# A change to a kernel

A Trainium2 kernel in Tile. Each change is traced through the code before it is run; then its result is given, and at the end why.

## The inputs

From the reference program:

~~~python
D_MODEL = 1024
BATCH = 1
SEQ = 512
DEPTH = 2
N_MIXERS = 2
HEAD_DIM = 64
V_DIM = 2 * HEAD_DIM
N_HEADS = D_MODEL // V_DIM
QK_WIDTH = N_HEADS * 2 * HEAD_DIM
V_WIDTH = N_HEADS * V_DIM
ROT_DIM = HEAD_DIM // 4
ROPE_THETA = 500000.0
Q_BLOCK = 128
CONV_WIDTH = 3
CONV_DIM = D_MODEL
D_FF = 4 * D_MODEL
EPS = 1e-6
N_ATTN = (DEPTH + 1) // 2
N_CONV = DEPTH // 2
kernel_name = "hybrid_diffattn_shortconv_sandwich"
_drawn_inputs = setup_inputs
def setup_inputs(seed: int = 0) -> dict:
    key = jax.random.key(seed)
    ks = jax.random.split(key, 20)
    f32 = jnp.float32
    D = D_MODEL
    def nrm(k, shape, scale):
        return jax.random.normal(k, shape, f32) * scale
    return {
        "x": nrm(ks[0], (BATCH, SEQ, D), 1.0),
        "attn_w_qkv": nrm(ks[1], (N_ATTN, D, 2 * QK_WIDTH + V_WIDTH), D ** -0.5),
        "attn_w_o": nrm(ks[2], (N_ATTN, V_WIDTH, D), V_WIDTH ** -0.5),
        "attn_lambda_q1": nrm(ks[3], (N_ATTN, HEAD_DIM), 0.1),
        "attn_lambda_k1": nrm(ks[4], (N_ATTN, HEAD_DIM), 0.1),
        "attn_lambda_q2": nrm(ks[5], (N_ATTN, HEAD_DIM), 0.1),
        "attn_lambda_k2": nrm(ks[6], (N_ATTN, HEAD_DIM), 0.1),
        "attn_subln_g": 1.0 + nrm(ks[7], (N_ATTN, V_DIM), 0.02),
        "conv_w_in": nrm(ks[8], (N_CONV, D, 3 * CONV_DIM), D ** -0.5),
        "conv_w": nrm(ks[9], (N_CONV, CONV_WIDTH, CONV_DIM), CONV_WIDTH ** -0.5),
        "conv_w_out": nrm(ks[10], (N_CONV, CONV_DIM, D), CONV_DIM ** -0.5),
        "mlp_w_up": nrm(ks[11], (DEPTH, D, D_FF), D ** -0.5),
        "mlp_w_down": nrm(ks[12], (DEPTH, D_FF, D), D_FF ** -0.5),
        "norm_mixer_pre": 1.0 + nrm(ks[13], (DEPTH, D), 0.02),
        "norm_mixer_post": 1.0 + nrm(ks[14], (DEPTH, D), 0.02),
        "norm_mlp_pre": 1.0 + nrm(ks[15], (DEPTH, D), 0.02),
        "norm_mlp_post": 1.0 + nrm(ks[16], (DEPTH, D), 0.02),
    }
def setup_inputs(seed=0):
    import zlib
    import numpy as np
    out = dict(_drawn_inputs(seed))
    spreads = {}
    factors = {'attn_lambda_q2': 64.0,
     'attn_subln_g': 7.956,
     'norm_mlp_pre': 2.735,
     'norm_mlp_post': 3.34,
     'norm_mixer_post': 2.91}
    for name, (base, spread) in spreads.items():
        noise = np.random.default_rng([zlib.crc32(name.encode()), seed]).standard_normal(out[name].shape)
        drawn = base * np.exp(spread * noise) if base else spread * noise
        out[name] = __import__('jax').numpy.asarray(drawn.astype(out[name].dtype))
    for name, factor in factors.items():
        out[name] = (out[name] * factor).astype(out[name].dtype)
    return out
~~~

## The kernel

This version passes the check below.

~~~python
from contextlib import ExitStack
import numpy as np
import concourse.bass as bass
import concourse.tile as tile
from concourse import mybir
from concourse.masks import make_causal_mask, make_identity
from concourse._compat import with_exitstack
F32 = mybir.dt.float32
F32R = mybir.dt.float32r
AF = mybir.ActivationFunctionType
ALU = mybir.AluOpType
AX = mybir.AxisListType
P = 128
T = 512
NB = T // P
D = 1024
KT = D // P
FF = 4 * D
FT = FF // P
H = 8
HD = 64
EPS = 1e-6
LAMBDA_INIT = 0.8 - 0.6 * 1.0
DOWN_GROUPS = (4, 4, 4, 4, 4, 4, 2, 6)
MASKED = -3.0e38
SLOTS = 9
RAWS = 3
@with_exitstack
def trunk(ctx: ExitStack, tc: tile.TileContext, x, xT, w_qk, w_v, w_o, w_in, w_out,
          w_up, w_down, rows, cols, lam4, rope, out):
    nc = tc.nc
    PE, ACT, DVE, POOL = nc.tensor, nc.scalar, nc.vector, nc.gpsimd
    const = ctx.enter_context(tc.tile_pool(name="const", bufs=1))
    wp = ctx.enter_context(tc.tile_pool(name="wp", bufs=SLOTS))
    up_ = ctx.enter_context(tc.tile_pool(name="u", bufs=9))
    st = ctx.enter_context(tc.tile_pool(name="st", bufs=4))
    ps = ctx.enter_context(tc.tile_pool(name="ps", bufs=1, space=bass.MemoryType.PSUM))
    banks = {i: ps.tile([P, 512], F32, name=f"bank{i}") for i in (0, 1, 6, 7)}
    joined = ExitStack()
    ps2 = joined.enter_context(tc.tile_pool(name="ps2", bufs=1, space=bass.MemoryType.PSUM))
    pairs = [ps2.tile([P, 2, 512], F32, name=f"pair{i}") for i in range(2)]
    banks.update({2 + i: pairs[i // 2][:, i % 2, :] for i in range(4)})
    ALL = slice(None)
    def small(name, n=1):
        return st.tile([P, n], F32, tag=f"st{n}", name=name, bufs=12)
    def part(pair, *idx):
        return pair[0][idx], pair[1][idx]
    def mm3(o, a, b, start, stop):
        PE.matmul(o, lhsT=a[0], rhs=b[0], start=start, stop=False)
        PE.matmul(o, lhsT=a[0], rhs=b[1], start=False, stop=False)
        PE.matmul(o, lhsT=a[1], rhs=b[0], start=False, stop=stop)
    def rsqrt(r, ms, eps):
        DVE.tensor_scalar(r, ms, eps, None, op0=ALU.add)
        POOL.tensor_tensor(r, r, mhalf[:, :ms.shape[-1]], op=ALU.pow)
        return r
    due = []
    def after(n, fn):
        due.append([n, fn])
    def step(fn):
        fn()
        for d in due:
            d[0] -= 1
        while due and min(d[0] for d in due) <= 0:
            k = min(range(len(due)), key=lambda i: due[i][0])
            due.pop(k)[1]()
    starts = [sum(DOWN_GROUPS[:g]) for g in range(len(DOWN_GROUPS))]
    group = [list(range(s, s + n)) for s, n in zip(starts, DOWN_GROUPS)]
    conv_order = [8, 16, 0, 9, 17, 1] + [r * KT + ct for ct in range(2, KT) for r in (1, 2, 0)]
    order = [("v", k, w_v[k]) for k in range(KT)]
    order += [(n, h, w_qk[2 * h + i]) for h in range(H) for i, n in enumerate("qk")]
    order += [("wo", k, w_o[k]) for k in range(KT)]
    def mlp_order(l):
        o = [(f"up{l}", i, w_up[l, i]) for i in group[0]]
        for g in range(len(group)):
            if g + 1 < len(group):
                o += [(f"up{l}", i, w_up[l, i]) for i in group[g + 1]]
            o += [(f"dn{l}", i, w_down[l, i]) for i in group[g]]
        return o
    order += mlp_order(0)
    order += [("ci", i, w_in[i]) for i in conv_order]
    order += [("wc", k, w_out[k]) for k in range(KT)]
    order += mlp_order(1)
    place = {(n, i): j for j, (n, i, _) in enumerate(order)}
    raws, units, xts = [], [], []
    n_done = [0]
    def issue():
        while len(raws) < min(len(order), len(units) + RAWS):
            n, i, src = order[len(raws)]
            if n == "v":
                xt = t512(ap, f"xt_{i}", "a", RAWS)
                nc.sync.dma_start(xt, xT[i])
                xts.append(xt)
            raw = wp.tile([P, 1024], F32, tag="raw", name=f"raw_{n}_{i}", bufs=RAWS)
            for s in pieces(len(raws) == 0):
                nc.sync.dma_start(raw[:, s], src[:, s])
            raws.append(raw)
    def pieces(cut):
        return (slice(0, 512), slice(512, 1024)) if cut else (slice(0, 1024),)
    def split_to(j):
        for j_ in range(len(units), min(j + 1, len(order), n_done[0] + SLOTS)):
            n, i, _ = order[j_]
            raw = raws[j_]
            if n == "v":
                split_xT(i)
            hi = wp.tile([P, 1024], F32R, tag="whi", name=f"hi_{n}_{i}")
            lo = wp.tile([P, 1024], F32R, tag="wlo", name=f"lo_{n}_{i}")
            for s in pieces(j_ < 2 or n in "qk"):
                (DVE.tensor_copy if j_ < 1 else ACT.copy)(hi[:, s], raw[:, s])
                DVE.tensor_tensor(lo[:, s], raw[:, s], hi[:, s].bitcast(F32), op=ALU.subtract)
            units.append((hi, lo))
            issue()
    def use(n, i, lead=3):
        j = place[n, i]
        split_to(j + lead)
        assert j < len(units), (n, i)
        return units[j]
    def done(n, i):
        assert place[n, i] == n_done[0], (n, i)
        n_done[0] += 1
    def u_tile(name):
        return (up_.tile([P, T], F32R, tag="u_hi", name=f"{name}_hi"),
                up_.tile([P, T], F32R, tag="u_lo", name=f"{name}_lo"))
    hT = (const.tile([P, KT, T], F32R, name="hT_hi"), const.tile([P, KT, T], F32R, name="hT_lo"))
    acc = const.tile([P, NB, D], F32, name="acc")
    col = const.tile([P, 33], F32, name="col")
    nc.sync.dma_start(col, cols)
    g_pre = col[:, 0:8]
    w_conv = col[:, 9:33].rearrange("p (k c) -> p k c", k=3)
    def split_xT(kt):
        hi, lo, g = hT[0][:, kt, :], hT[1][:, kt, :], g_pre[:, kt:kt + 1]
        ACT.activation(hi, xts[kt], AF.Copy, scale=g)
        DVE.scalar_tensor_tensor(lo, xts[kt], g, hi.bitcast(F32), op0=ALU.mult, op1=ALU.subtract)
    attn = ExitStack()
    ap = attn.enter_context(tc.tile_pool(name="attn", bufs=2))
    ropes = ap.tile([P, 2, 2, T], F32, name="ropes", bufs=1)
    def t512(pool, name, tag, bufs):
        return pool.tile([P, 512], F32, tag=tag, name=name, bufs=bufs)
    issue()
    ident = const.tile([P, P], F32, name="ident")
    make_identity(nc, ident)
    mask = const.tile([P, P], F32, name="mask")
    make_causal_mask(nc, mask, MASKED)
    mhalf = const.tile([P, 4], F32, name="mhalf")
    POOL.memset(mhalf, -0.5)
    ones = const.tile([P, P], F32, name="ones")
    POOL.memset(ones, 1.0)
    g_sub = const.tile([P, 1], F32, name="g_sub")
    DVE.tensor_scalar(g_sub, col[:, 8:9], (1.0 - LAMBDA_INIT) * P ** 0.5, None, op0=ALU.mult)
    ss0 = small("ss0", 4)
    for kt in range(KT):
        w = use("v", kt, lead=1)
        last = kt == KT - 1
        def one(b, n, ai, bi):
            PE.matmul(banks[2 * b + n], lhsT=hT[ai][:, kt, b * P:(b + 1) * P], rhs=w[bi][:, n * 512:(n + 1) * 512],
                      start=kt == 0 and ai + bi == 0, stop=last and ai == 1)
        passes = [(0, 0), (0, 1), (1, 0)]
        if last:
            for b in range(NB):
                for n in range(2):
                    for a in passes:
                        one(b, n, *a)
        else:
            for a in passes:
                for n in range(2):
                    for b in range(NB):
                        one(b, n, *a)
        done("v", kt)
        if kt in (2, 3, 4, 5):
            b = kt - 2
            xb = ap.tile([P, D], F32, tag="p", name=f"xb_{b}")
            nc.sync.dma_start(xb, x[b * P:(b + 1) * P, :])
            after(1, lambda b=b, xb=xb: ACT.activation(xb, xb, AF.Square, scale=D ** -0.5, accum_out=ss0[:, b:b + 1]))
        step(lambda: None)
    for i in range(2):
        nc.sync.dma_start(ropes[:, i], rope)
    r0 = rsqrt(small("r0", 4), ss0, EPS)
    dg = t512(ap, "dg", "c", 2)
    for b in range(NB):
        POOL.tensor_scalar(dg[:, b * P:(b + 1) * P], ident, r0[:, b:b + 1], None, op0=ALU.mult)
    v_sb = acc
    for b in range(NB):
        for n in range(2):
            o = v_sb[:, b, n * 512:(n + 1) * 512]
            if n == 0:
                ACT.activation(o, banks[2 * b + n], AF.Copy, scale=r0[:, b:b + 1])
            else:
                DVE.tensor_scalar(o, banks[2 * b + n], r0[:, b:b + 1], None, op0=ALU.mult)
    def rope_tables():
        r_ps = banks[7]
        for b in range(NB):
            PE.matmul(r_ps[:, b * P:(b + 1) * P], lhsT=ones, rhs=dg[:, b * P:(b + 1) * P], start=True, stop=True)
        for i, sc in enumerate((HD ** -0.5, 1.0)):
            for j in range(2):
                DVE.scalar_tensor_tensor(ropes[:, i, j], r_ps, sc, ropes[:, i, j], op0=ALU.mult, op1=ALU.mult)
    l4 = ap.tile([P, 4, HD], F32, tag="a", name="l4", bufs=3)
    nc.sync.dma_start(l4, lam4.partition_broadcast(P))
    lp = ap.tile([P, 2, HD], F32, tag="aT", name="lp", bufs=2)
    DVE.tensor_tensor(lp, l4[:, 0:4:2, :], l4[:, 1:4:2, :], op=ALU.mult)
    ls = small("ls", 2)
    DVE.tensor_reduce(ls, lp, axis=AX.X, op=ALU.add)
    le = small("le", 2)
    ACT.activation(le, ls, AF.Exp)
    neg_lam = const.tile([P, 1], F32, name="neg_lam")
    DVE.tensor_tensor(neg_lam, le[:, 1:2], le[:, 0:1], op=ALU.subtract)
    DVE.tensor_scalar(neg_lam, neg_lam, -LAMBDA_INIT, None, op0=ALU.add)
    swap = [(j + 8) % 16 if j < 16 else j for j in range(32)]
    qk, oT = {}, {}
    def rotate(i, which, h, p):
        sw = t512(ap, f"sw_{which}{h}", "c", 2)
        DVE.stream_shuffle(sw, p, swap)
        t1 = t512(ap, f"t1_{which}{h}", "d", 2)
        DVE.tensor_tensor(t1, p, ropes[:, i, 0], op=ALU.mult)
        POOL.tensor_tensor(sw, sw, ropes[:, i, 1], op=ALU.mult)
        POOL.tensor_tensor(t1, t1, sw, op=ALU.add)
        hi = ap.tile([P, T], F32R, tag=f"{which}hi", name=f"{which}hi_{h}")
        lo = ap.tile([P, T], F32R, tag=f"{which}lo", name=f"{which}lo_{h}")
        qk[which, h] = hi, lo
        def split():
            ACT.copy(hi, t1)
            DVE.tensor_tensor(lo, t1, hi.bitcast(F32), op=ALU.subtract)
        after(6, split)
    def projections():
        for h in range(H):
            for i, which in enumerate("qk"):
                w = use(which, h, lead=1)
                p = banks[i]
                for kt in range(KT):
                    yield lambda: mm3(p, part(w, ALL, slice(kt * P, (kt + 1) * P)), part(hT, ALL, kt),
                                      kt == 0, kt == KT - 1)
                done(which, h)
                rotate(i, which, h, p)
    def out_projection(name, tiles, ends, runs):
        last = {b: max(r for r, run in enumerate(runs) if run[0] == b) for b in range(NB)}
        left = {k: NB for k in range(KT)}
        for r, (b, bk, ks) in enumerate(runs):
            o = banks[bk], banks[bk + 1]
            for k in ks:
                while k not in tiles or (due and name == "wo" and k == KT - 1):
                    yield lambda: None
                w = use(name, k, lead=2)
                for n in range(2):
                    yield lambda: mm3(o[n], part(tiles[k], ALL, slice(b * P, (b + 1) * P)),
                                      part(w, ALL, slice(n * 512, (n + 1) * 512)), k == 0, k == KT - 1)
                left[k] -= 1
                if left[k] == 0:
                    done(name, k)
            if last[b] == r:
                ends(b, o)
    def wo_end(b, o):
        block_end(f"wo{b}", b, o, norm_rows[0], norm_rows[1], 12)
    def fillers():
        yield from projections()
        yield from out_projection("wo", oT, wo_end, [
            (0, 0, range(6)), (1, 4, range(6)), (0, 0, (6,)), (1, 4, (6,)), (2, 2, range(4)), (0, 0, (7,)),
            (2, 2, (4, 5)), (1, 4, (7,)), (2, 2, (6, 7)), (3, 0, range(KT))])
    unit = {}
    def at(u, stage):
        if 0 <= u < H * NB:
            stage(u)
    def stage_scores(u):
        h, i = divmod(u, NB)
        q, k = qk["q", h], qk["k", h]
        w = (i + 1) * P
        s = pairs[u % 2] if u < 31 else pairs[0]
        for a, b_ in ((0, 0), (0, 1), (1, 0)):
            for c in range(2):
                cr = slice(c * HD, (c + 1) * HD)
                PE.matmul(s[:, c, :max(w, 256)], lhsT=q[a][cr, i * P:(i + 1) * P], rhs=k[b_][cr, :max(w, 256)],
                          start=a + b_ == 0, stop=a == 1)
        nm = small(f"nm_{u}", 2)
        sums = small(f"sums_{u}", 2)
        p = ap.tile([P, 2, T], F32, tag="p", name=f"p_{u}")
        dgl = s[:, :, i * P:w]
        DVE.tensor_tensor(dgl, dgl, mask.unsqueeze(1).broadcast_to([P, 2, P]), op=ALU.add)
        DVE.tensor_reduce(nm, s[:, :, :w], axis=AX.X, op=ALU.max, negate=True)
        unit[u] = s, nm, p, sums
    def stage_exp(u):
        w = (u % NB + 1) * P
        s, nm, p, sums = unit[u]
        for c in range(2):
            ACT.activation(p[:, c, :w], s[:, c, :w], AF.Exp, bias=nm[:, c:c + 1], accum_out=sums[:, c:c + 1])
        unit[u] = p, sums
    def stage_mix(u):
        h, i = divmod(u, NB)
        w = (i + 1) * P
        p, sums = unit[u]
        if i == 0:
            unit["rc", h] = ap.tile([P, 2, NB], F32, tag="rc", name=f"rc_{h}")
            unit["r1", h] = unit["rc", h][:, 0, :]
            unit["ss", h] = ap.tile([P, NB], F32, tag="ss", name=f"ss_{h}")
            unit["f", h] = ap.tile([P, NB], F32, tag="f", name=f"f_{h}")
        rho, rc = small(f"rho_{u}"), unit["rc", h][:, :, i]
        DVE.reciprocal(rc, sums)
        DVE.tensor_scalar(rho, sums[:, 0:1], rc[:, 1:2], neg_lam, op0=ALU.mult, op1=ALU.mult)
        a = t512(ap, f"a_{u}", "a", 3)
        DVE.scalar_tensor_tensor(a[:, :w], p[:, 1, :w], rho, p[:, 0, :w], op0=ALU.mult, op1=ALU.add)
        unit[u] = a
    def stage_turn(u):
        w = (u % NB + 1) * P
        a, t = unit[u], banks[7]
        for j in range(u % NB + 1):
            PE.transpose(t[:, j * P:(j + 1) * P], a[:, j * P:(j + 1) * P], ident)
        aT = t512(ap, f"aT_{u}", "aT", 2)
        ACT.copy(aT[:, :w], t[:, :w])
        unit[u] = aT
    def stage_values(u):
        h, i = divmod(u, NB)
        aT, o = unit.pop(u), banks[6][:, i * P:(i + 1) * P]
        for j in range(i + 1):
            PE.matmul(o, lhsT=aT[:, j * P:(j + 1) * P], rhs=v_sb[:, j, h * P:(h + 1) * P],
                      start=j == 0, stop=j == i)
        sq = ap.tile([P, P], F32, tag="sq", name=f"sq_{u}", bufs=1)
        ACT.activation(sq, o, AF.Square, scale=unit["r1", h][:, i:i + 1], accum_out=unit["ss", h][:, i:i + 1])
    def stage_rms(u):
        h, i = divmod(u, NB)
        rsqrt(unit["f", h][:, i:i + 1], unit["ss", h][:, i:i + 1], P * EPS)
    def stage_norm(u):
        h, i = divmod(u, NB)
        b0, n = (i, 1) if h == H - 1 else (0, NB)
        if b0 + n != i + 1:
            return
        s = slice(b0 * P, (i + 1) * P)
        f, r1 = (unit[t, h][:, b0:i + 1] for t in ("f", "r1"))
        DVE.tensor_tensor(f, f, r1, op=ALU.mult)
        on = t512(ap, f"on_{u}", "d", 2)
        DVE.tensor_tensor(on[:, s].rearrange("p (b e) -> p b e", b=n), banks[6][:, s].rearrange("p (b e) -> p b e", b=n),
                          f.unsqueeze(2).broadcast_to([P, n, P]), op=ALU.mult)
        unit["on", u] = on, s
    def stage_out(u):
        if ("on", u) not in unit:
            return
        h, i = divmod(u, NB)
        on, s = unit.pop(("on", u))
        for b in range(s.start // P, s.stop // P):
            PE.transpose(banks[7][:, b * P:(b + 1) * P], on[:, b * P:(b + 1) * P], ident)
        if s.start == 0:
            unit["oT", h] = u_tile(f"oT_{h}")
        hi, lo = (t[:, s] for t in unit["oT", h])
        ACT.activation(hi, banks[7][:, s], AF.Copy, scale=g_sub)
        DVE.scalar_tensor_tensor(lo, banks[7][:, s], g_sub, hi.bitcast(F32), op0=ALU.mult, op1=ALU.subtract)
        if i == NB - 1:
            oT[h] = unit["oT", h]
    fill = fillers()
    def run(n):
        for _ in range(n):
            fn = next(fill, None)
            if fn is None:
                step(lambda: None)
            else:
                step(fn)
    run(4)
    rope_tables()
    run(18)
    for u in range(H * NB + 4):
        at(u - 2, stage_turn)
        at(u - 1, stage_mix)
        at(u - 3, stage_norm)
        at(u, stage_scores)
        run(1)
        at(u - 2, stage_values)
        at(u - 3, stage_out)
        at(u, stage_exp)
        run(2)
        at(u - 2, stage_rms)
        run(1)
    while due:
        run(1)
    attn.close()
    late = ctx.enter_context(tc.tile_pool(name="late", bufs=2))
    x_sb = late.tile([P, NB, D], F32, name="x_sb", bufs=1)
    def row(i, name):
        r = late.tile([P, D], F32, tag="row", name=name, bufs=2)
        nc.sync.dma_start(r, rows[i:i + 1, :].partition_broadcast(P))
        return r
    def block_end(name, b, halves, g_post, g_next, wait, last=False):
        ss = small(f"ss_{name}", 2)
        mg = []
        for n in range(2):
            junk = t512(late, f"jk_{name}_{n}", "jk", 2)
            ACT.activation(junk, halves[n], AF.Square, scale=D ** -0.5, accum_out=ss[:, n:n + 1])
            if n == 0:
                DVE.tensor_scalar(ss[:, 0:1], ss[:, 0:1], EPS, None, op0=ALU.add)
            m = t512(late, f"mg_{name}_{n}", "mg", 3)
            DVE.tensor_tensor(m, halves[n], g_post[:, n * 512:(n + 1) * 512], op=ALU.mult)
            mg.append(m)
        r = rsqrt(small(f"r_{name}"), ss[:, 1:2], ss[:, 0:1])
        ss2 = small(f"ss2_{name}", 2)
        for n in range(2):
            xn = x_sb[:, b, n * 512:(n + 1) * 512]
            DVE.scalar_tensor_tensor(xn, mg[n], r, xn, op0=ALU.mult, op1=ALU.add)
            if last:
                nc.sync.dma_start(out[b * P:(b + 1) * P, n * 512:(n + 1) * 512], xn)
                continue
            junk = t512(late, f"jk2_{name}_{n}", "jk", 2)
            ACT.activation(junk, xn, AF.Square, scale=D ** -0.5, accum_out=ss2[:, n:n + 1])
            if n == 0:
                DVE.tensor_scalar(ss2[:, 0:1], ss2[:, 0:1], EPS, None, op0=ALU.add)
        if last:
            return
        r2 = rsqrt(small(f"r2_{name}"), ss2[:, 1:2], ss2[:, 0:1])
        hns = []
        for n in range(2):
            hn = t512(late, f"hn_{name}_{n}", "hn", 4)
            DVE.scalar_tensor_tensor(hn, x_sb[:, b, n * 512:(n + 1) * 512], r2, g_next[:, n * 512:(n + 1) * 512],
                                     op0=ALU.mult, op1=ALU.mult)
            hns.append(hn)
        def turn():
            for n in range(2):
                tp = banks[6 + n]
                for j in range(4):
                    PE.transpose(tp[:, j * P:(j + 1) * P], hns[n][:, j * P:(j + 1) * P], ident)
                tpv = tp.rearrange("p (k t) -> p k t", k=4)
                ks, ts = slice(4 * n, 4 * n + 4), slice(b * P, (b + 1) * P)
                ACT.copy(hT[0][:, ks, ts], tpv)
                DVE.tensor_tensor(hT[1][:, ks, ts], tpv, hT[0][:, ks, ts].bitcast(F32), op=ALU.subtract)
        after(wait, turn)
    turn_bank = [0]
    def bank():
        turn_bank[0] += 1
        return banks[(turn_bank[0] - 1) % 6]
    def feature_tiles(name, tiles, finish, halves=False):
        os = [bank() for i in tiles]
        cuts = [slice(0, 256), slice(256, 512)] if halves else [slice(0, 512)]
        for cut in cuts:
            for i, o in zip(tiles, os):
                w = use(name, i)
                for kt in range(KT):
                    step(lambda: mm3(o[:, cut], part(w, ALL, slice(kt * P, (kt + 1) * P)),
                                     part(hT, ALL, kt, cut), kt == 0, kt == KT - 1))
                if cut.stop == T:
                    done(name, i)
                    finish(i, o)
    g_post0 = row(0, "g_post0")
    for b in range(NB):
        nc.sync.dma_start(x_sb[:, b, :], x[b * P:(b + 1) * P, :])
        if b == 0:
            norm_rows = g_post0, row(1, "g_pre1")
    for fn in fill:
        step(fn)
    joined.close()
    ps4 = ctx.enter_context(tc.tile_pool(name="ps4", bufs=1, space=bass.MemoryType.PSUM))
    banks.update({i: ps4.tile([P, 512], F32, name=f"bank{i}") for i in range(2, 6)})
    turn_bank[0] = 2
    def mlp(l, g_post, g_next):
        us = {}
        def finish(i, o):
            sq = t512(late, f"relu_{l}_{i}", "relu", 3)
            ACT.activation(sq, o, AF.Relu)
            ACT.activation(sq, sq, AF.Square)
            u = u_tile(f"u_{l}_{i}")
            DVE.tensor_copy(u[0], sq)
            DVE.tensor_tensor(u[1], sq, u[0].bitcast(F32), op=ALU.subtract)
            us[i] = u
        def up(g):
            if g == 0:
                feature_tiles(f"up{l}", group[0], finish, True)
            else:
                for i in group[g]:
                    feature_tiles(f"up{l}", [i], finish)
        def down(g):
            last = g == len(group) - 1
            for b in range(NB):
                os = []
                for n in range(2):
                    o = bank()
                    for i in group[g]:
                        w = use(f"dn{l}", i)
                        step(lambda: mm3(o, part(us[i], ALL, slice(b * P, (b + 1) * P)),
                                         part(w, ALL, slice(n * 512, (n + 1) * 512)), i == group[g][0], i == group[g][-1]))
                        if (b, n) == (NB - 1, 1):
                            done(f"dn{l}", i)
                    an = acc[:, b, n * 512:(n + 1) * 512]
                    if g == 0:
                        DVE.tensor_copy(an, o)
                    else:
                        DVE.tensor_tensor(an, o, an, op=ALU.add)
                    os.append(an)
                if last:
                    block_end(f"m{l}_{b}", b, os, g_post, g_next, 12, last=l == 1)
        up(0)
        for g in range(len(group)):
            if g + 1 < len(group):
                up(g + 1)
            down(g)
    mlp(0, row(2, "g_post1"), row(3, "g_pre2"))
    zT = {}
    held = {}
    upad = [acc[:, i, 0:T + 2] for i in range(2)]
    for t in upad:
        POOL.memset(t[:, 0:2], 0.0)
    def conv_finish(i, o):
        role, ct = divmod(i, KT)
        if role == 1:
            held["c"] = t512(late, f"c_{ct}", "relu", 3)
            ACT.copy(held["c"], o)
        if role == 2:
            uu = upad[ct % 2]
            DVE.tensor_tensor(uu[:, 2:], o, held["c"], op=ALU.mult)
            y = t512(late, f"y_{ct}", "mg", 3)
            ACT.activation(y, uu[:, 0:T], AF.Copy, scale=w_conv[:, 0, ct:ct + 1])
            for s in (1, 2):
                DVE.scalar_tensor_tensor(y, uu[:, s:s + T], w_conv[:, s, ct:ct + 1], y, op0=ALU.mult, op1=ALU.add)
            held["y"] = y
        if role == 0:
            z = t512(late, f"z_{ct}", "hn", 4)
            DVE.tensor_tensor(z, o, held["y"], op=ALU.mult)
            u = u_tile(f"z_{ct}")
            ACT.copy(u[0], z)
            DVE.tensor_tensor(u[1], z, u[0].bitcast(F32), op=ALU.subtract)
            zT[ct] = u
    feature_tiles("ci", conv_order[:4], conv_finish, True)
    for i in conv_order[4:]:
        feature_tiles("ci", [i], conv_finish)
    g_post, g_next = row(4, "g_post2"), row(5, "g_pre3")
    for fn in out_projection("wc", zT, lambda b, o: block_end(f"wc{b}", b, o, g_post, g_next, 12),
                             [(b, 2 * (b % 3), range(KT)) for b in range(NB)]):
        step(fn)
    turn_bank[0] = 2
    mlp(1, row(6, "g_post3"), None)
def _rope_table():
    half = HD // 8
    pos = np.arange(T, dtype=np.float32)
    inv = np.float32(500000.0) ** (-np.arange(0, 2 * half, 2, dtype=np.float32) / np.float32(2 * half))
    ang = (pos[:, None] * inv[None, :].astype(np.float32)).astype(np.float32)
    c, s = np.cos(ang).astype(np.float32).T, np.sin(ang).astype(np.float32).T
    tab = np.zeros((HD, 2, T), np.float32)
    tab[:, 0] = 1.0
    tab[:half, 0], tab[half:2 * half, 0] = c, c
    tab[:half, 1], tab[half:2 * half, 1] = -s, s
    return np.concatenate([tab, tab], axis=0)
def _feature_tiles(w):
    n = w.shape[1] // P
    return np.ascontiguousarray(w.reshape(KT, P, n, P).transpose(2, 1, 0, 3)).reshape(n, P, KT * P)
def _lay_out(i):
    qkv = i["attn_w_qkv"][0]
    qk = np.stack([qkv[:, :D].reshape(D, H, P), qkv[:, D:2 * D].reshape(D, H, P)], axis=2).reshape(D, 2 * D)
    cols = np.concatenate(
        [i["norm_mixer_pre"][0].reshape(KT, P).T, i["attn_subln_g"][0].reshape(1, P).T]
        + [i["conv_w"][0, k].reshape(KT, P).T for k in range(3)], axis=1)
    rows = np.stack([i["norm_mixer_post"][0], i["norm_mlp_pre"][0], i["norm_mlp_post"][0], i["norm_mixer_pre"][1],
                     i["norm_mixer_post"][1], i["norm_mlp_pre"][1], i["norm_mlp_post"][1]])
    lam4 = np.stack([i[f"attn_lambda_{n}"][0] for n in ("q1", "k1", "q2", "k2")])[None]
    x = i["x"][0]
    return {
        "x": x,
        "xT": np.ascontiguousarray(x.T).reshape(KT, P, T),
        "w_qk": _feature_tiles(qk),
        "w_v": np.ascontiguousarray(qkv[:, 2 * D:]).reshape(KT, P, D),
        "w_o": i["attn_w_o"][0].reshape(KT, P, D),
        "w_in": _feature_tiles(i["conv_w_in"][0]),
        "w_out": i["conv_w_out"][0].reshape(KT, P, D),
        "w_up": np.stack([_feature_tiles(i["mlp_w_up"][l]) for l in range(2)]),
        "w_down": i["mlp_w_down"].reshape(2, FT, P, D),
        "rows": rows,
        "cols": cols,
        "lam4": lam4,
        "rope": _rope_table(),
    }
def kernel(**inputs):
    import concourse.bacc as bacc
    from concourse.bass_utils import run_bass_kernel_spmd
    nc = bacc.Bacc("TRN2", target_bir_lowering=False, num_devices=1, dynamic_dma_scratch_size=1024)
    arrays, args = {}, []
    for name, a in _lay_out({k: np.asarray(v) for k, v in inputs.items()}).items():
        a = np.ascontiguousarray(a)
        arrays[f"in_{name}"] = a
        args.append(nc.dram_tensor(f"in_{name}", a.shape, mybir.dt.from_np(a.dtype), kind="ExternalInput").ap())
    args.append(nc.dram_tensor("out_x", (T, D), F32, kind="ExternalOutput").ap())
    with tile.TileContext(nc) as tc:
        trunk(tc, *args)
    r = run_bass_kernel_spmd(nc, [arrays], core_ids=[0])
    return r.results[0]["out_x"].reshape(1, T, D)
~~~

## The check

Each version is built for the chip and then run in the instruction-level simulator with its race detector on. The run must end, and the outputs must be finite and agree with the reference within bounds. A version can fail by a data race, a semaphore race, a deadlock, NaN or inf, wrong values, a read of memory that it has not written, or a refusal by the build. The simulator fills memory that was never written with NaN and refuses most reads of bytes that still belong to an earlier tile. Tile gives a tile its slot at its first write; tiles of one tag take their slots in the order in which the code first writes them, while other ready work may be reordered; a deadlock over slots is found when the kernel is built. The race detector takes semaphore waits and drains, with what follows from them, as order. Queue order serves between TensorE's matmuls and transposes, except in the row-tile case below; on another engine it does not order a compute instruction's write after an earlier compute instruction's read, whatever the distance. It also counts as data races, when nothing orders them, two engines on one PSUM bank and 32-partition quadrant, reads included; two matmuls from different row tiles of one tiling mode into one bank and quadrant; and two Pool instructions in which different Q7 cores both read or both write the same 16 partitions, the cores being counted from each operand's start partition. A wait on an engine's compute instruction covers its earlier compute instructions. Most reads of SBUF or PSUM bytes last written under another tensor's name are refused, padding included.

## Change 1, to the kernel above

~~~diff
--- before.py
+++ after.py
@@ -21,9 +21,11 @@
 HD = 64
 EPS = 1e-6
 LAMBDA_INIT = 0.8 - 0.6 * 1.0
-DOWN_GROUPS = (4, 4, 4, 4, 4, 4, 2, 6)
+DOWN_GROUPS = (4, 4, 4, 4, 4, 4, 8)
 MASKED = -3.0e38
 SLOTS = 9
+WARM = 9
+HALVED = 6
 RAWS = 3
 @with_exitstack
 def trunk(ctx: ExitStack, tc: tile.TileContext, x, xT, w_qk, w_v, w_o, w_in, w_out,
@@ -56,10 +58,10 @@
     due = []
     def after(n, fn):
         due.append([n, fn])
-    def step(fn):
+    def step(fn, size=1.0):
         fn()
         for d in due:
-            d[0] -= 1
+            d[0] -= size
         while due and min(d[0] for d in due) <= 0:
             k = min(range(len(due)), key=lambda i: due[i][0])
             due.pop(k)[1]()
@@ -69,13 +71,13 @@
     order = [("v", k, w_v[k]) for k in range(KT)]
     order += [(n, h, w_qk[2 * h + i]) for h in range(H) for i, n in enumerate("qk")]
     order += [("wo", k, w_o[k]) for k in range(KT)]
+    mlp_steps = [("up", 0)]
+    for g in range(len(group) - 1):
+        mlp_steps += [("up", g + 1), ("dn", g)] if g + 2 < len(group) else [("dn", g), ("up", g + 1)]
+    mlp_steps += [("dn", len(group) - 1)]
     def mlp_order(l):
-        o = [(f"up{l}", i, w_up[l, i]) for i in group[0]]
-        for g in range(len(group)):
-            if g + 1 < len(group):
-                o += [(f"up{l}", i, w_up[l, i]) for i in group[g + 1]]
-            o += [(f"dn{l}", i, w_down[l, i]) for i in group[g]]
-        return o
+        src = {"up": w_up, "dn": w_down}
+        return [(f"{n}{l}", i, src[n][l, i]) for n, g in mlp_steps for i in group[g]]
     order += mlp_order(0)
     order += [("ci", i, w_in[i]) for i in conv_order]
     order += [("wc", k, w_out[k]) for k in range(KT)]
@@ -88,14 +90,19 @@
             n, i, src = order[len(raws)]
             if n == "v":
                 xt = t512(ap, f"xt_{i}", "a", RAWS)
-                nc.sync.dma_start(xt, xT[i])
                 xts.append(xt)
             raw = wp.tile([P, 1024], F32, tag="raw", name=f"raw_{n}_{i}", bufs=RAWS)
-            for s in pieces(len(raws) == 0):
+            for p in range(2 if len(raws) == 0 else 1):
+                if n == "v":
+                    s = pieces(512, len(raws) == 0)[p]
+                    nc.sync.dma_start(xt[:, s], xT[i][:, s])
+                    if i == p == 0:
+                        nc.sync.dma_start(col, cols)
+                s = pieces(1024, len(raws) == 0)[p]
                 nc.sync.dma_start(raw[:, s], src[:, s])
             raws.append(raw)
-    def pieces(cut):
-        return (slice(0, 512), slice(512, 1024)) if cut else (slice(0, 1024),)
+    def pieces(n, cut):
+        return (slice(0, n // 2), slice(n // 2, n)) if cut else (slice(0, n),)
     def split_to(j):
         for j_ in range(len(units), min(j + 1, len(order), n_done[0] + SLOTS)):
             n, i, _ = order[j_]
@@ -104,7 +111,7 @@
                 split_xT(i)
             hi = wp.tile([P, 1024], F32R, tag="whi", name=f"hi_{n}_{i}")
             lo = wp.tile([P, 1024], F32R, tag="wlo", name=f"lo_{n}_{i}")
-            for s in pieces(j_ < 2 or n in "qk"):
+            for s in pieces(1024, j_ < 2 or n in "qk"):
                 (DVE.tensor_copy if j_ < 1 else ACT.copy)(hi[:, s], raw[:, s])
                 DVE.tensor_tensor(lo[:, s], raw[:, s], hi[:, s].bitcast(F32), op=ALU.subtract)
             units.append((hi, lo))
@@ -123,27 +130,31 @@
     hT = (const.tile([P, KT, T], F32R, name="hT_hi"), const.tile([P, KT, T], F32R, name="hT_lo"))
     acc = const.tile([P, NB, D], F32, name="acc")
     col = const.tile([P, 33], F32, name="col")
-    nc.sync.dma_start(col, cols)
     g_pre = col[:, 0:8]
     w_conv = col[:, 9:33].rearrange("p (k c) -> p k c", k=3)
     def split_xT(kt):
-        hi, lo, g = hT[0][:, kt, :], hT[1][:, kt, :], g_pre[:, kt:kt + 1]
-        ACT.activation(hi, xts[kt], AF.Copy, scale=g)
-        DVE.scalar_tensor_tensor(lo, xts[kt], g, hi.bitcast(F32), op0=ALU.mult, op1=ALU.subtract)
+        g = g_pre[:, kt:kt + 1]
+        for s in pieces(T, kt == 0):
+            hi, lo = hT[0][:, kt, s], hT[1][:, kt, s]
+            ACT.activation(hi, xts[kt][:, s], AF.Copy, scale=g)
+            DVE.scalar_tensor_tensor(lo, xts[kt][:, s], g, hi.bitcast(F32), op0=ALU.mult, op1=ALU.subtract)
     attn = ExitStack()
     ap = attn.enter_context(tc.tile_pool(name="attn", bufs=2))
     ropes = ap.tile([P, 2, 2, T], F32, name="ropes", bufs=1)
     def t512(pool, name, tag, bufs):
         return pool.tile([P, 512], F32, tag=tag, name=name, bufs=bufs)
     issue()
+    ones = const.tile([P, P], F32, name="ones")
+    DVE.memset(ones, 1.0)
+    ACT.copy(st.tile([P, 1], F32, name="first"), ones[:, 0:1])
+    for _ in range(WARM):
+        PE.matmul(banks[7][:, :P], lhsT=ones, rhs=ones, start=True, stop=True)
     ident = const.tile([P, P], F32, name="ident")
     make_identity(nc, ident)
     mask = const.tile([P, P], F32, name="mask")
     make_causal_mask(nc, mask, MASKED)
     mhalf = const.tile([P, 4], F32, name="mhalf")
     POOL.memset(mhalf, -0.5)
-    ones = const.tile([P, P], F32, name="ones")
-    POOL.memset(ones, 1.0)
     g_sub = const.tile([P, 1], F32, name="g_sub")
     DVE.tensor_scalar(g_sub, col[:, 8:9], (1.0 - LAMBDA_INIT) * P ** 0.5, None, op0=ALU.mult)
     ss0 = small("ss0", 4)
@@ -218,7 +229,7 @@
         def split():
             ACT.copy(hi, t1)
             DVE.tensor_tensor(lo, t1, hi.bitcast(F32), op=ALU.subtract)
-        after(6, split)
+        after(8, split)
     def projections():
         for h in range(H):
             for i, which in enumerate("qk"):
@@ -229,6 +240,7 @@
                                       kt == 0, kt == KT - 1)
                 done(which, h)
                 rotate(i, which, h, p)
+    opened = []
     def out_projection(name, tiles, ends, runs):
         last = {b: max(r for r, run in enumerate(runs) if run[0] == b) for b in range(NB)}
         left = {k: NB for k in range(KT)}
@@ -245,9 +257,11 @@
                 if left[k] == 0:
                     done(name, k)
             if last[b] == r:
+                while not opened:
+                    yield lambda: None
                 ends(b, o)
     def wo_end(b, o):
-        block_end(f"wo{b}", b, o, norm_rows[0], norm_rows[1], 12)
+        block_end(f"wo{b}", b, o, norm_rows[0], norm_rows[1], 18)
     def fillers():
         yield from projections()
         yield from out_projection("wo", oT, wo_end, [
@@ -372,32 +386,29 @@
         r = late.tile([P, D], F32, tag="row", name=name, bufs=2)
         nc.sync.dma_start(r, rows[i:i + 1, :].partition_broadcast(P))
         return r
-    def block_end(name, b, halves, g_post, g_next, wait, last=False):
-        ss = small(f"ss_{name}", 2)
+    def block_end(name, b, parts, g_post, g_next, wait, last=False, cuts=(slice(0, 512), slice(512, 1024))):
+        def mean_square(srcs, tag):
+            ss = [small(f"{tag}_{name}_{n}") for n in range(len(srcs))]
+            for n, src in enumerate(srcs):
+                junk = late.tile([P, 512], F32, tag="jk", name=f"jk{tag}_{name}_{n}")
+                ACT.activation(junk[:, :src.shape[-1]], src, AF.Square, scale=D ** -0.5, accum_out=ss[n])
+                if n < len(srcs) - 1:
+                    DVE.tensor_scalar(ss[n], ss[n], EPS if n == 0 else ss[n - 1], None, op0=ALU.add)
+            return rsqrt(small(f"r{tag}_{name}"), ss[-1], ss[-2])
         mg = []
-        for n in range(2):
-            junk = t512(late, f"jk_{name}_{n}", "jk", 2)
-            ACT.activation(junk, halves[n], AF.Square, scale=D ** -0.5, accum_out=ss[:, n:n + 1])
-            if n == 0:
-                DVE.tensor_scalar(ss[:, 0:1], ss[:, 0:1], EPS, None, op0=ALU.add)
-            m = t512(late, f"mg_{name}_{n}", "mg", 3)
-            DVE.tensor_tensor(m, halves[n], g_post[:, n * 512:(n + 1) * 512], op=ALU.mult)
+        for n, (p, c) in enumerate(zip(parts, cuts)):
+            m = t512(late, f"mg_{name}_{n}", "mg", 3)[:, :c.stop - c.start]
+            DVE.tensor_tensor(m, p, g_post[:, c], op=ALU.mult)
             mg.append(m)
-        r = rsqrt(small(f"r_{name}"), ss[:, 1:2], ss[:, 0:1])
-        ss2 = small(f"ss2_{name}", 2)
-        for n in range(2):
-            xn = x_sb[:, b, n * 512:(n + 1) * 512]
-            DVE.scalar_tensor_tensor(xn, mg[n], r, xn, op0=ALU.mult, op1=ALU.add)
+        r = mean_square(parts, "a")
+        for m, c in zip(mg, cuts):
+            xn = x_sb[:, b, c]
+            DVE.scalar_tensor_tensor(xn, m, r, xn, op0=ALU.mult, op1=ALU.add)
             if last:
-                nc.sync.dma_start(out[b * P:(b + 1) * P, n * 512:(n + 1) * 512], xn)
-                continue
-            junk = t512(late, f"jk2_{name}_{n}", "jk", 2)
-            ACT.activation(junk, xn, AF.Square, scale=D ** -0.5, accum_out=ss2[:, n:n + 1])
-            if n == 0:
-                DVE.tensor_scalar(ss2[:, 0:1], ss2[:, 0:1], EPS, None, op0=ALU.add)
+                nc.sync.dma_start(out[b * P:(b + 1) * P, c], xn)
         if last:
             return
-        r2 = rsqrt(small(f"r2_{name}"), ss2[:, 1:2], ss2[:, 0:1])
+        r2 = mean_square([x_sb[:, b, c] for c in cuts], "b")
         hns = []
         for n in range(2):
             hn = t512(late, f"hn_{name}_{n}", "hn", 4)
@@ -426,7 +437,8 @@
                 w = use(name, i)
                 for kt in range(KT):
                     step(lambda: mm3(o[:, cut], part(w, ALL, slice(kt * P, (kt + 1) * P)),
-                                     part(hT, ALL, kt, cut), kt == 0, kt == KT - 1))
+                                     part(hT, ALL, kt, cut), kt == 0, kt == KT - 1),
+                         (cut.stop - cut.start) / 512)
                 if cut.stop == T:
                     done(name, i)
                     finish(i, o)
@@ -435,6 +447,7 @@
         nc.sync.dma_start(x_sb[:, b, :], x[b * P:(b + 1) * P, :])
         if b == 0:
             norm_rows = g_post0, row(1, "g_pre1")
+    opened.append(True)
     for fn in fill:
         step(fn)
     joined.close()
@@ -453,35 +466,39 @@
             us[i] = u
         def up(g):
             if g == 0:
-                feature_tiles(f"up{l}", group[0], finish, True)
-            else:
-                for i in group[g]:
+                feature_tiles(f"up{l}", range(HALVED), finish, True)
+            for i in group[g]:
+                if i >= HALVED:
                     feature_tiles(f"up{l}", [i], finish)
         def down(g):
             last = g == len(group) - 1
             for b in range(NB):
-                os = []
-                for n in range(2):
-                    o = bank()
+                if last and l == 1 and b == NB - 1:
+                    runs = [[slice(0, 512)], [slice(512, 768)], [slice(768, 1024)]]
+                elif last:
+                    runs = [[slice(0, 512), slice(512, 1024)]]
+                else:
+                    runs = [[slice(0, 512)], [slice(512, 1024)]]
+                for run in runs:
+                    os = [bank() for c in run]
                     for i in group[g]:
                         w = use(f"dn{l}", i)
-                        step(lambda: mm3(o, part(us[i], ALL, slice(b * P, (b + 1) * P)),
-                                         part(w, ALL, slice(n * 512, (n + 1) * 512)), i == group[g][0], i == group[g][-1]))
-                        if (b, n) == (NB - 1, 1):
+                        for c, o in zip(run, os):
+                            step(lambda: mm3(o[:, :c.stop - c.start], part(us[i], ALL, slice(b * P, (b + 1) * P)),
+                                             part(w, ALL, c), i == group[g][0], i == group[g][-1]))
+                        if b == NB - 1 and run is runs[-1]:
                             done(f"dn{l}", i)
-                    an = acc[:, b, n * 512:(n + 1) * 512]
-                    if g == 0:
-                        DVE.tensor_copy(an, o)
-                    else:
-                        DVE.tensor_tensor(an, o, an, op=ALU.add)
-                    os.append(an)
+                    for c, o in zip(run, os):
+                        a, o = acc[:, b, c], o[:, :c.stop - c.start]
+                        if g == 0:
+                            DVE.tensor_copy(a, o)
+                        else:
+                            DVE.tensor_tensor(a, o, a, op=ALU.add)
                 if last:
-                    block_end(f"m{l}_{b}", b, os, g_post, g_next, 12, last=l == 1)
-        up(0)
-        for g in range(len(group)):
-            if g + 1 < len(group):
-                up(g + 1)
-            down(g)
+                    cuts = [c for run in runs for c in run]
+                    block_end(f"m{l}_{b}", b, [acc[:, b, c] for c in cuts], g_post, g_next, 18, last=l == 1, cuts=cuts)
+        for n, g in mlp_steps:
+            (up if n == "up" else down)(g)
     mlp(0, row(2, "g_post1"), row(3, "g_pre2"))
     zT = {}
     held = {}
@@ -508,11 +525,11 @@
             ACT.copy(u[0], z)
             DVE.tensor_tensor(u[1], z, u[0].bitcast(F32), op=ALU.subtract)
             zT[ct] = u
-    feature_tiles("ci", conv_order[:4], conv_finish, True)
-    for i in conv_order[4:]:
+    feature_tiles("ci", conv_order[:HALVED], conv_finish, True)
+    for i in conv_order[HALVED:]:
         feature_tiles("ci", [i], conv_finish)
     g_post, g_next = row(4, "g_post2"), row(5, "g_pre3")
-    for fn in out_projection("wc", zT, lambda b, o: block_end(f"wc{b}", b, o, g_post, g_next, 12),
+    for fn in out_projection("wc", zT, lambda b, o: block_end(f"wc{b}", b, o, g_post, g_next, 18),
                              [(b, 2 * (b % 3), range(KT)) for b in range(NB)]):
         step(fn)
     turn_bank[0] = 2
~~~

### Trace

1. The hunks in order.
 - `DOWN_GROUPS` becomes `(4, 4, 4, 4, 4, 4, 8)`; `WARM`, `HALVED` are new.
 - `step` takes a `size` that is subtracted from each `due` counter.
 - `mlp_steps` orders up and down groups; `mlp_order` follows it.
 - `issue`/`pieces`/`split_xT` cut the first loads and move the `col` load.
 - `ones` moves to DVE; a one-column ACT copy `first` and nine warm-up matmuls into `banks[7]` are added.
 - `rotate`: `after(6, split)` becomes `after(8, split)`.
 - `opened` gates `ends`; turn waits go from 12 to 18.
 - `block_end` is rewritten with `mean_square`, one-column `small` tiles, tag `jk`.
 - `feature_tiles` passes a size; `up`, `down` and the conv start use `HALVED` and column cuts.

2. Groups and weight order. The sum is 6*4+8 = 32 = FT. `mlp_steps` is up0, up1, dn0, up2, dn1, up3, dn2, up4, dn3, up5, dn4, dn5, up6, dn6. `up(0)` runs tiles 0..5; `up(1)` then skips 4, 5 and runs 6, 7. The order list has up 0..7 before dn0, so `done` meets its assertion. Live `u` tiles: 8 before dn0, 8 after each up(g+1), and 8 at up6 because dn5 precedes it. The limit is 9, so this closes.

3. Weight slots with six halved tiles. During the first cut nothing is done, and tile 5 asks for base+5+3 = base+8. `n_done[0] + SLOTS` is base+9, exclusive, so nine units fit in nine slots. Six calls to `bank()` give six different banks. In the conv, `conv_order[:6]` is 8, 16, 0, 9, 17, 1: in the second cut the finishes run role 1, 2, 0 for ct 0, then ct 1, so `held` is consumed in order.

4. First loads. Does `split_xT` read `col` before its load? `issue()` at i == p == 0 issues the load after `col` has been created, and the first `split_xT` comes later from `use("v", 0)`. `pieces` is a closure defined before the call to `issue()`. `xt` halves of 256 and `raw` halves of 512 cover their tiles. Closed.

5. Warm-up. `ones` is written by DVE before the matmuls and the ACT copy read it. `banks[7]` receives a fresh start=True matmul at kt 0 (b=3, n=1) from the same TensorE queue, and fp32 operands are legal there. Closed.

6. The split delay. `split` writes `hi` and `lo` of a q or k tile; `stage_scores` reads them as `k[b_][cr, ...]`. Is the split always emitted before the scores? The count is by `step`, one per `run` unit. `projections` yields 8 times for q and 8 for k. The code after the eighth yield runs on the next `next(fill)`, so q of head 0 is registered in call 9 and k of head 0 in call 17. The step of that same call already decrements, so k's counter after step n is 8-(n-16) = 24-n, which reaches zero at step 24.

7. Steps before the first scores: `run(4)`, `rope_tables()`, `run(18)` make 22. At u = 0 `stage_turn`, `stage_mix` and `stage_norm` are skipped by `at`, and `at(u, stage_scores)` runs with 22 steps done. With the old 6, k's counter reached zero at 16+6 = 22, just in time. With 8, two steps are missing, and only `run(1)` after the scores makes it 23, then the next `run(2)` 24.

8. Could anything make that earlier? `size` defaults to 1.0 and the fillers use the default. `due` pops only at counters <= 0. q of head 0 is popped at step 16, which is fine. `qk["k", 0]` is stored at once by `rotate`, so no KeyError stops the trace; the tiles exist but have no writer yet. `khi_0` and `klo_0` are read by the first score matmuls before any write in program order.

9. A middle and the last head. Each u takes 4 steps, so scores of u = 4h come after 22+16h steps. k of head h is registered in call 16h+17 and is split at step 16h+24. For h = 3 this is 70 against 72, for h = 7 it is 134 against 136. Every head is two steps late. From h = 1 on, too, the tiles are new (`khi_h`, two buffers), so the first unit of every head reads a tile with no earlier write. Tile orders by access history in program order, so it makes the later split wait for the earlier read, never the reverse.

10. Remaining places. Block 1's wo turn is registered with 4+16 = 20 steps before the first `up`, against 18. Block 3's turn needs 18 and the first cut supplies 6*8*0.5 = 24 before cut 1 reads tokens 256..511. `opened` delays `ends` until `norm_rows` and `x_sb` exist. These close.

11. `mean_square` with two or three parts: `ss[0]` gets EPS, later ones add the previous tile as a `[P, 1]` scalar, and `rsqrt` adds `ss[-2]` last. With three parts the sum is complete. `mg` views match the cut widths. Closed.

12. Weighing. The one fault is the split delay: the scores of unit 0 read the k tiles before their first write on every schedule, since the program order itself is wrong. The tiles hold no data under their name at that point, so the forecast is a refused or NaN-filled read of unwritten memory. A build-time stumble over a tile without a slot is the less likely face of the same fault.

Verdict before the run: it reads memory that it has not written, or goes out of bounds (chance of passing: 4 in 100).

### Result

The version read memory that it had not written, or went out of bounds.

~~~text
RuntimeError: Attempt to read data for sbuf tensor khi_0_539 (id: 79) accessed memory that's uninitialized
~~~

## Why change 1 failed

Another version passed the same check. Against the failing version:

~~~diff
--- before.py
+++ after.py
@@ -225,11 +225,11 @@
         POOL.tensor_tensor(t1, t1, sw, op=ALU.add)
         hi = ap.tile([P, T], F32R, tag=f"{which}hi", name=f"{which}hi_{h}")
         lo = ap.tile([P, T], F32R, tag=f"{which}lo", name=f"{which}lo_{h}")
-        qk[which, h] = hi, lo
         def split():
+            qk[which, h] = hi, lo
             ACT.copy(hi, t1)
             DVE.tensor_tensor(lo, t1, hi.bitcast(F32), op=ALU.subtract)
-        after(8, split)
+        after(5, split)
     def projections():
         for h in range(H):
             for i, which in enumerate("qk"):
~~~

The message names `khi_0`, the high half of head 0's k tile. `rotate` creates it, but only the deferred `split` writes it, with `ACT.copy(hi, t1)`. Change 1 raised the delay to `after(8, split)`.

k of head 0 is registered inside fill call 17, and the step of that call already decrements the counter. The split is therefore emitted in step 24. Only `run(4)` and `run(18)`, 22 steps, precede `at(u, stage_scores)` for u = 0. `qk[which, h] = hi, lo` was set at once, so the score matmuls take tiles that no earlier instruction writes. Each head is two steps late in the same way.

The passing kernel's `after(6, split)` fires in step 22, exactly in time. The repair's `after(5, split)` fires in step 21, and this cures the fault. Moving the `qk` entry into `split` is a guard: a late split would then stop as a missing key.

The deciding rule, that the score matmuls' reads need an earlier write, comes from the message; the order comes from the code. A chip would be harmed too (not run), because the emitted program multiplies unwritten SBUF bytes into the scores.

The trace in hindsight. The forecast was right. Steps 6 to 9 decided it: the split in step 24, the scores after 22 steps, both recounted. One count in step 10 is false: with `name == "wo"` and `k == KT - 1`, `out_projection` yields idle steps while `due` is not empty, so block 1's turn is already emitted before block 2's k = 7 matmuls, and 40 steps, not 20, lie between its registration and the first `up`. The error is on the safe side, and that place closes as the step says. The message settles the choice in step 12: the simulator refused the read, and the build did not stumble. It names `khi_0`, as step 8 predicted; the later heads of step 9 were not run to a failure. The repair leaves the other places untouched, and that version passed, so the closures of steps 2 to 5, 10 and 11 held in the simulator. No second fault was named.

To carry over. When a change raises the delay of a deferred write counted in emitted steps, recount the steps from its registration to the first reader: here six were available (steps 17 to 22), the old delay of 6 used all of them, and 8 overshot by two.
